# A change to a kernel

A Trainium2 kernel in Tile for eight cores. Each change is traced through the code before it is run; then its result is given, and at the end why.

## The inputs

From the reference program:

~~~python
D_MODEL = 2048
BATCH = 1
SEQ = 256
DEPTH = 1
HEAD_DIM = 128
A_HEADS = D_MODEL // (2 * HEAD_DIM)
A_WIDTH = A_HEADS * HEAD_DIM
DILATED_PAIRS = ((128, 1), (512, 4), (2048, 16))
BLK = 128
ROPE_THETA = 500000.0
A_ROT_DIM = HEAD_DIM // 4
B_HEADS = D_MODEL // (2 * HEAD_DIM)
MLA_Q_RANK = D_MODEL // 4
MLA_KV_RANK = D_MODEL // 4
MLA_NOPE = 128
MLA_ROPE = 64
MLA_V = 128
B_WIDTH = B_HEADS * MLA_V
MIX_WIDTH = A_WIDTH + B_WIDTH
IN_SPLITS = [A_WIDTH, 2 * A_WIDTH, 3 * A_WIDTH, 3 * A_WIDTH + MLA_Q_RANK,
             3 * A_WIDTH + MLA_Q_RANK + MLA_KV_RANK]
IN_COLS = 3 * A_WIDTH + MLA_Q_RANK + MLA_KV_RANK + MLA_ROPE
PEER_HEADS = 8
PEER_N_KEYS = 128
PEER_N_EXPERTS = PEER_N_KEYS ** 2
PEER_TOPK = 16
PEER_KEY_DIM = 256
PEER_CHUNK = 128
DN_ALPHA = (2 * DEPTH) ** 0.25
DN_BETA = (8 * DEPTH) ** -0.25
kernel_name = 'hybrid_dilated_mla_peer_block'
_first_inputs = setup_float32
_narrow_inputs = setup_float32
~~~

The reference program's inputs, by name, type and shape, before any split over the cores:

~~~text
x: bfloat16 [1, 256, 2048]
c: bfloat16 [1, 2048]
w_ada: bfloat16 [1, 2048, 12288]
b_ada: bfloat16 [1, 12288]
w_in: bfloat16 [1, 2048, 4160]
g_q_lat: bfloat16 [1, 512]
g_kv_lat: bfloat16 [1, 512]
w_uq: bfloat16 [1, 512, 1536]
w_uk: bfloat16 [1, 512, 1024]
w_uv: bfloat16 [1, 512, 1024]
g_out_a: bfloat16 [1, 1024]
g_out_b: bfloat16 [1, 1024]
w_o: bfloat16 [1, 2048, 2048]
ln1_g: bfloat16 [1, 2048]
ln1_b: bfloat16 [1, 2048]
w_pq: bfloat16 [1, 2048, 2048]
sub_key_1: bfloat16 [1, 128, 128]
sub_key_2: bfloat16 [1, 128, 128]
u_table: bfloat16 [1, 16384, 2048]
v_table: bfloat16 [1, 16384, 2048]
ln2_g: bfloat16 [1, 2048]
ln2_b: bfloat16 [1, 2048]
~~~

## The kernel

This version passes the check below. Parts that the changes do not touch are left out, as marked.

~~~python
import math
import ml_dtypes
import numpy as np
import concourse.bass as bass
from concourse import mybir
BF = mybir.dt.bfloat16
F32 = mybir.dt.float32
U32 = mybir.dt.uint32
ALU = mybir.AluOpType
ACTF = mybir.ActivationFunctionType
AX = mybir.AxisListType
G8 = [list(range(8))]
ALPHA = 2.0 ** 0.25
NEG = -1.0e30
SHARD8 = ("core_a", "core_b", "hbm")
def input_shard_spec():
    return {
        "u_table": (None, SHARD8, None),
        "v_table": (None, SHARD8, None),
        "w_pq": (None, None, SHARD8),
        "w_uq": (None, None, SHARD8),
        "w_uk": (None, None, SHARD8),
# ... lines 23 to 29 left out
def _constants():
# ... lines 31 to 35 left out
    rope[:32, 0] = np.cos(np.tile(inv_a, 2)[:, None] * t)
    rope[:32, 1] = np.sin(np.tile(inv_a, 2)[:, None] * t)
    rope[:, 2] = np.cos(np.tile(inv_b, 2)[:, None] * t)
    rope[:, 3] = np.sin(np.tile(inv_b, 2)[:, None] * t)
# ... lines 40 to 56 left out
    for i in range(32):
        pb[32 + i, i] = -1
        pb[i, 32 + i] = 1
    iota2 = np.broadcast_to(np.repeat(np.arange(128), 2)[None], (128, 256))
    mats = np.concatenate([eye, np.ones((128, 128)), pa, pb, iota2], 1).astype(bf)
    ioa = np.zeros((8, 128, 32), bf)
    for e in range(8):
        ioa[e] = np.repeat(np.arange(16) + 16 * e, 2)[None]
    io16 = np.broadcast_to(np.arange(16, dtype=np.float32)[None], (128, 16)).copy()
    return rope, masks, cmask, mats, ioa, io16
def kernel(tc, ins, outs):
    nc = tc.nc
    V, S, P, T = nc.vector, nc.scalar, nc.gpsimd, nc.tensor
# ... lines 70 to 76 left out
    pid = nc.sync.partition_id()
    dma = nc.sync.dma_start
    dma2 = nc.scalar.dma_start
    x = ins["x"][0]
    w_ada = ins["w_ada"][0]
    w_in = ins["w_in"][0]
    def dep(a, b, sync=True):
        tc.add_manual_dep(a.ins, b.ins.name, mybir.DependencyInfo(mybir.DependencyClass.Sync if sync else mybir.DependencyClass.NoSync, mybir.DependencyReason.DATA))
    chain = []
    bulk_depth = [3]
    def bulk(out, in_, depth=None):
        depth = depth or bulk_depth[0]
        ld = dma(out=out, in_=in_)
        if len(chain) >= depth:
            dep(ld, chain[-depth])
        chain.append(ld)
        return ld
    def gather(out_ap, in_ap, pattern):
        with tc.collective(replica_groups=G8, shared_outs=[out_ap], sems=1) as cc:
            inc = cc.remote_dma_broadcast_einops(out_ap, in_ap, remote_sem=cc.sems[0], repeat=pattern)
            cc.wait_inc(cc.sems[0], inc, acquire=[out_ap])
    def alltoall(out_ap, in_ap, pattern):
        with tc.collective(replica_groups=G8, shared_outs=[out_ap], sems=1) as cc:
            inc = cc.remote_dma_broadcast_einops(out_ap, in_ap, remote_sem=cc.sems[0], rearrange=pattern)
            cc.wait_inc(cc.sems[0], inc, acquire=[out_ap])
    from contextlib import ExitStack
    with ExitStack() as es:
        per = es.enter_context(tc.tile_pool(name="per", bufs=1))
        psp = es.enter_context(tc.psum_pool(name="ps", bufs=8))
        sm = es.enter_context(tc.tile_pool(name="sm", bufs=2))
        def bank(dt=F32):
            return psp.tile([128, 512 if dt == F32 else 1024], dt, tag="b", name="bk")
        def ptile(shape, dt, name):
            return per.tile(shape, dt, name=name)
        e1_cm = tc.tile_pool(name="e1", bufs=1)
        e1 = e1_cm.__enter__()
        ad_cm = tc.tile_pool(name="ad", bufs=1)
        ad = ad_cm.__enter__()
        e2_cm = tc.tile_pool(name="e2", bufs=1, side="right")
        ea = e2_cm.__enter__()
# ... lines 117 to 120 left out
        V.memset(eps6[:], 1e-6)
        def rsq(dst, src, eps, scale=1.0):
            S.activation(dst, src, ACTF.Ln, bias=eps[:], scale=scale)
            S.activation(dst, dst, ACTF.Exp, scale=-0.5)
        xt = [e1.tile([128, 2048], BF, name="xt%d" % i) for i in range(2)]
        cvec = ptile([16, 128], BF, "cvec")
# ... lines 127 to 132 left out
        for i in range(2):
            dma(out=xt[i][:], in_=x[i * 128:(i + 1) * 128])
        ada = {}
        def load_ada(m):
            w = ad.tile([128, 16, 256], BF, name="ada%d" % m, tag="ada%d" % {1: 0, 0: 1, 2: 2, 4: 0, 3: 1}[m])
            ada[m] = w
            for j in range(2):
                f = bulk if m > 1 else dma
                f(out=w[:, j * 8:(j + 1) * 8], in_=w_ada[j * 1024:(j + 1) * 1024, bass.ds(pid * 256 + m * 2048, 256)].rearrange("(k p) f -> p k f", p=128))
        load_ada(1)
# ... lines 143 to 150 left out
        bvec = ptile([6, 256], BF, "bvec")
        dma(out=bvec[:], in_=ins["b_ada"][0].rearrange("(m f) -> m f", m=6)[:, bass.ds(pid * 256, 256)])
        rope_t = ea.tile([64, 4, 256], F32, name="rope_t")
        masks = ea.tile([128, 2, 256], F32, name="masks")
        cmask = ea.tile([128, 2, 256], BF, name="cmask")
        def load_win(name, off, n, dyn=True):
            w = e1.tile([128, 16, n], BF, name=name)
            src = w_in[:, bass.ds(pid * n + off, n)] if dyn else w_in[:, off:off + n]
            for j in range(2):
                bulk(w[:, j * 8:(j + 1) * 8], src[j * 1024:(j + 1) * 1024].rearrange("(k p) f -> p k f", p=128))
            return w
        w_c = load_win("w_c", 3072, 128)
        w_uq = ea.tile([128, 4, 192], BF, name="w_uq")
        w_uk = ea.tile([128, 4, 128], BF, name="w_uk")
        w_uv = ea.tile([128, 4, 128], BF, name="w_uv")
# ... lines 166 to 175 left out
        xo = ea.tile([128, 2, 256], BF, name="xo")
        bulk(xo[:], x[:, bass.ds(pid * 256, 256)].rearrange("(i p) f -> p i f", p=128))
        def transpose(out_ap, in_ap):
            n = in_ap.shape[0]
            T.transpose(out_ap, in_ap, ident[0:n, 0:n])
# ... lines 181 to 184 left out
        th = ptile([128, 16], F32, "th")
        S.activation(th[:], cT[:], ACTF.Exp, scale=-1.0)
        V.tensor_scalar(th[:], th[:], 1.0, None, ALU.add)
        V.reciprocal(th[:], th[:])
# ... lines 189 to 192 left out
        def mod_cols(pm, col, m):
            for h in range(2):
                for k in range(16):
                    T.matmul(pm[:, 2 * (col + h):2 * (col + h) + 2], lhsT=ada[m][:, k, h * 128:(h + 1) * 128], rhs=cact[:, k], start=(k == 0), stop=(k == 15))
# ... lines 197 to 209 left out
        xnT = e1.tile([128, 16, 256], BF, name="xnT")
        hT = e1.tile([128, 16, 256], BF, name="hT")
        for i in range(2):
            st = sm.tile([128, 4, 6], F32, name="st")
            for j in range(4):
                V.bn_stats(st[:, j], xt[i][:, j * 512:(j + 1) * 512])
            mv = sm.tile([128, 2], F32, name="mv")
# ... lines 217 to 219 left out
            for g in range(2):
                pb = bank(BF)
                for k in range(8):
                    transpose(pb[:, k * 128:(k + 1) * 128], xt[i][:, (g * 8 + k) * 128:(g * 8 + k + 1) * 128])
                (V.tensor_copy if g else S.copy)(xnT[:, g * 8:g * 8 + 8, i * 128:(i + 1) * 128], pb[:].rearrange("p (k t) -> p k t", k=8))
        M1 = ptile([128, 8, 4], F32, "M1")
        gather(M1[:], mod1[:], "R p f -> S p R f")
        for k in range(16):
            sc, sh = M1[:, k // 2, 2 + k % 2:3 + k % 2], M1[:, k // 2, k % 2:1 + k % 2]
            if k % 3 == 2:
                S.activation(hT[:, k], xnT[:, k], ACTF.Identity, bias=sh, scale=sc)
            else:
                V.tensor_scalar(hT[:, k], xnT[:, k], sc, sh, ALU.mult, ALU.add)
        es.enter_context(tc.manual_schedule(engines={mybir.EngineType.PE, mybir.EngineType.DVE, mybir.EngineType.Activation}))
        def proj(out_ap, w, n=128):
            for k in range(16):
                T.matmul(out_ap, lhsT=w[:, k, 0:n], rhs=hT[:, k], start=(k == 0), stop=(k == 15))
        pc = bank()
        proj(pc[:, 0:256], w_c)
        cown = ea.tile([128, 256], F32, name="cown")
        V.tensor_copy(cown[:], pc[:, 0:256])
        call = ea.tile([128, 8, 256], F32, name="call")
        gather(call[:], cown[:], "R p f -> S p R f")
        bulk_depth[0] = 2
        load_ada(2)
        w_o = ea.tile([128, 16, 256], BF, name="w_o")
        for j in range(2):
            bulk(w_o[:, j * 8:(j + 1) * 8], ins["w_o"][0][j * 1024:(j + 1) * 1024].rearrange("(k p) f -> p k f", p=128))
        load_ada(4)
        load_ada(3)
        vT = ptile([128, 28], F32, "vT")
        pb = bank(BF)
        transpose(pb[:, 0:28], vec[:])
        V.tensor_copy(vT[:], pb[:, 0:28])
        w_uq32 = ea.tile([128, 4, 192], F32, name="w_uq32")
        w_uk32 = ea.tile([128, 4, 128], F32, name="w_uk32")
        for k in range(4):
            V.tensor_scalar(w_uk32[:, k], w_uk[:, k], vT[:, 8 + k:9 + k], None, ALU.mult)
        for k in range(4):
            V.tensor_scalar(w_uq32[:, k], w_uq[:, k], vT[:, 4 + k:5 + k], None, ALU.mult)
        lg_, lb_ = vT[:, 0:2], vT[:, 2:4]
        ident32 = ptile([128, 128], F32, "ident32")
        V.tensor_copy(ident32[:], ident)
# ... lines 263 to 266 left out
        IN = 1.0 / 2048
# ... lines 268 to 282 left out
        perm_b32 = ea.tile([64, 64], F32, name="perm_b32")
        V.tensor_copy(perm_b32[:], perm_b[0:64])
        def rope_fix(dst, raw, n, perm, cos, sin):
            w = raw.shape[-1]
            sw = bank()
            T.matmul(sw[0:n, 0:w], lhsT=perm[0:n, 0:n], rhs=raw[0:n], start=True, stop=True)
            t1 = ea.tile([n, w], F32, name="rp1", tag="rp1_%d" % w)
            t2 = ea.tile([n, w], F32, name="rp2", tag="rp2_%d" % w)
            r = w // 256
            cs = cos.unsqueeze(1).broadcast_to([n, r, 256])
            sn = sin.unsqueeze(1).broadcast_to([n, r, 256])
            V.tensor_tensor(t1[:].rearrange("p (r t) -> p r t", r=r), raw[0:n].rearrange("p (r t) -> p r t", r=r), cs, ALU.mult)
            V.tensor_tensor(t2[:].rearrange("p (r t) -> p r t", r=r), sw[0:n, 0:w].rearrange("p (r t) -> p r t", r=r), sn, ALU.mult)
            V.tensor_tensor(dst[0:n], t1[:], t2[:], ALU.add)
        qk = ea.tile([128, 512], BF, name="qk")
        pqk = bank()
        proj(pqk[:, 0:256], w_q)
        proj(pqk[:, 256:512], w_k)
        S.copy(qk[:], pqk[:])
        kn = ea.tile([128, 256], F32, name="kn")
        va = ea.tile([128, 2, 128], BF, name="va")
        qn = ea.tile([128, 256], F32, name="qn")
        qr = ea.tile([64, 256], F32, name="qr")
        kr = ea.tile([64, 256], F32, name="kr")
        rcol = ea.tile([128, 4], F32, name="rcol")
        vb = ea.tile([128, 2, 128], BF, name="vb")
        def score_b(ps, i, nk):
            T.matmul(ps, lhsT=qn[:, i * 128:(i + 1) * 128], rhs=kn[:, 0:nk], start=True, stop=False)
            T.matmul(ps, lhsT=qr[:, i * 128:(i + 1) * 128], rhs=kr[:, 0:nk], start=False, stop=True)
        def score_a(ps, i, nk):
            T.matmul(ps, lhsT=qk[:, i * 128:(i + 1) * 128], rhs=qk[:, 256:256 + nk], start=True, stop=True)
        BR = {"a": (score_a, masks, 128.0 ** -0.5, None, va), "b": (score_b, cmask, 192.0 ** -0.5, rcol, vb)}
        oT = [ea.tile([128, 2, 128], BF, name="oT%d" % i) for i in range(2)]
        G = [ea.tile([128, 8, 2, 128], BF, name="G%d" % i) for i in range(2)]
        ps_, lg_t, pe_t, mx_t, pt_t = {}, {}, {}, {}, {}
        def at_score(br, i):
            ps_[br, i] = bank()
            nk = (i + 1) * 128
            BR[br][0](ps_[br, i][:, 0:nk], i, nk)
        def at_max(br, i):
            _, mask, scale, rq, _ = BR[br]
            nk = (i + 1) * 128
            ps = ps_[br, i]
            lg = lg_t[br, i] = ea.tile([128, 256], F32, name="lg", tag="lg", bufs=4)
            if rq is None:
                V.tensor_tensor(lg[:, 0:nk], ps[:, 0:nk], mask[:, i, 0:nk], ALU.add)
            else:
                V.scalar_tensor_tensor(lg[:, 0:nk], ps[:, 0:nk], rq[:, i:i + 1], mask[:, i, 0:nk], ALU.mult, ALU.add)
            mx = mx_t[br, i] = ea.tile([128, 1], F32, name="mx", tag="mx", bufs=4)
            V.tensor_reduce(mx[:], lg[:, 0:nk], axis=AX.X, op=ALU.max)
            V.tensor_scalar(mx[:], mx[:], -scale, None, ALU.mult)
        def at_exp(br, i):
            scale = BR[br][2]
            nk = (i + 1) * 128
            pe = pe_t[br, i] = ea.tile([128, 256], BF, name="pe", tag="pe", bufs=4)
            l = ea.tile([128, 1], F32, name="l", tag="l", bufs=4)
            S.activation(pe[:, 0:nk], lg_t[br, i][:, 0:nk], ACTF.Exp, bias=mx_t[br, i][:], scale=scale, accum_out=l[:])
            V.reciprocal(l[:], l[:])
            V.tensor_scalar(pe[:, 0:nk], pe[:, 0:nk], l[:], None, ALU.mult)
        def at_tr(br, i):
            nk = (i + 1) * 128
            pb = bank(BF)
            for j in range(i + 1):
                transpose(pb[:, j * 128:(j + 1) * 128], pe_t[br, i][:, j * 128:(j + 1) * 128])
            pt = pt_t[br, i] = ea.tile([128, 2, 128], BF, name="pt", tag="pt", bufs=4)
            (V.tensor_copy if br == "b" else S.copy)(pt[:, 0:i + 1], pb[:, 0:nk].rearrange("p (j q) -> p j q", q=128))
        def at_out(br, i):
            vv = BR[br][4]
            po = bank()
            for j in range(i + 1):
                T.matmul(po[:, 0:128], lhsT=vv[:, j], rhs=pt_t[br, i][:, j], start=(j == 0), stop=(j == i))
            return (S.copy if br == "b" else V.tensor_copy)(oT[i][:, 1 if br == "b" else 0], po[:, 0:128])
        rope_fix(qk[:], qk[:], 32, perm_a, rope_t[0:32, 0], rope_t[0:32, 1])
        pn = bank()
        for k in range(4):
            T.matmul(pn[:, 256:512], lhsT=w_uk32[:, k], rhs=call[:, 4 + k], start=(k == 0), stop=(k == 3))
        csq = ea.tile([128, 8, 256], BF, name="csq")
        S.activation(csq[:, 4:8], call[:, 4:8], ACTF.Square)
        P.tensor_tensor(csq[:, 0:4], call[:, 0:4], call[:, 0:4], ALU.mult)
        ckb = ea.tile([128, 4, 256], BF, name="ckb")
# ... lines 363 to 368 left out
        at_max("a", 1)
        pss = bank()
        for k in range(4):
            T.matmul(pss[:, 0:256], lhsT=ones, rhs=csq[:, 4 + k], start=(k == 0), stop=(k == 3))
        rkb = ea.tile([128, 256], F32, name="rkb")
        rsq(rkb[:], pss[:, 0:256], eps6, 1.0 / 512)
        pqr = bank()
        for k in range(4):
            T.matmul(pqr[0:64, 0:256], lhsT=w_uq32[:, k, 128:192], rhs=call[:, k], start=(k == 0), stop=(k == 3))
        qr_raw = ea.tile([64, 256], F32, name="qr_raw")
        S.copy(qr_raw[:], pqr[0:64, 0:256])
        S.copy(qn[:], pn[:, 0:256])
        at_exp("a", 0)
        V.tensor_tensor(kn[:], pn[:, 256:512], rkb[:], ALU.mult)
        pr = bank()
        proj(pr[0:64, 0:256], w_kr, 64)
        kr_raw = ea.tile([64, 256], F32, name="kr_raw")
        S.copy(kr_raw[:], pr[0:64, 0:256])
        pst = bank()
        for w in range(2):
# ... lines 389 to 397 left out
        for i in range(2):
            for k in range(16):
                T.matmul(pv[:, i * 128:(i + 1) * 128], lhsT=hT[:, k, i * 128:(i + 1) * 128], rhs=w_v[:, k], start=(k == 0), stop=(k == 15))
        S.copy(va[:], pv[:, 0:256].rearrange("p (i e) -> p i e", i=2))
        at_tr("a", 0)
        at_exp("a", 1)
# ... lines 404 to 418 left out
        at_out("b", 0)
        gather(G[0][:].rearrange("p r b t -> p r (b t)"), oT[0][:].rearrange("p b t -> p (b t)"), "R p f -> S p R f")
        at_out("a", 1)
        at_tr("b", 1)
        at_out("b", 1)
        gather(G[1][:].rearrange("p r b t -> p r (b t)"), oT[1][:].rearrange("p b t -> p (b t)"), "R p f -> S p R f")
        mod2 = ptile([128, 3, 2], F32, "mod2")
        def mod_mm(ms):
            pm = bank()
            for n, m in enumerate(ms):
                mod_cols(pm, 2 * n, m)
            return pm
        def mod_ev(pm, n0, ms):
            w = 2 * len(ms)
            V.tensor_reduce(mod2[:, n0:n0 + len(ms)].rearrange("p m h -> p (m h)"), pm[:, 0:2 * w].rearrange("p (c a) -> p c a", a=2), axis=AX.X, op=ALU.add)
            for n, m in enumerate(ms):
                V.tensor_tensor(mod2[:, n0 + n], mod2[:, n0 + n], bada[:, m], ALU.add)
# ... lines 436 to 438 left out
        def own_vectors():
            V.tensor_tensor(gsv[:], lg_, s2v, ALU.mult)
            V.tensor_scalar(ccol[:, :, 0], gsv[:], -1.0, None, ALU.mult)
            V.tensor_tensor(ccol[:, :, 1], lb_, s2v, ALU.mult)
            V.tensor_copy(ccol[:, :, 2], s2v)
            V.tensor_copy(ccol[:, :, 3], e2v)
        xoT = ea.tile([128, 2, 256], F32, name="xoT")
        pb = bank(BF)
        for kk in range(2):
# ... lines 448 to 450 left out
        for k in range(16):
            if k % 3 == 2:
                S.activation(w_o[:, k], w_o[:, k], ACTF.Copy, scale=vT[:, 12 + k:13 + k])
            else:
                V.tensor_scalar(w_o[:, k], w_o[:, k], vT[:, 12 + k:13 + k], None, ALU.mult)
        UP = {}
        def u_tp(i):
            UP[i] = []
            for g in range(2):
                pb = bank(BF)
                for k in range(8):
                    transpose(pb[:, k * 128:(k + 1) * 128], uT[i][:, g * 8 + k])
                UP[i].append(pb)
        def u_te(i, engs):
            for g in range(2):
                dst = uT[i][:, g * 8:(g + 1) * 8]
                src = UP[i][g][:].rearrange("p (k e) -> p k e", k=8)
                (S.copy if engs[g] == "s" else V.tensor_copy)(dst, src)
        def u_transpose(i, engs="vs"):
            u_tp(i)
            u_te(i, engs)
        H = [ptile([128, 16, 128], BF, "H%d" % i) for i in range(2)]
        x1 = [ptile([128, 2, 128], F32, "x1_%d" % i) for i in range(2)]
        zs, SGs, PP, PSS = [], [], [], []
        CF = [(ptile([128, 7], F32, "cf%d" % i), ptile([128, 7], F32, "cg%d" % i)) for i in range(2)]
# ... lines 476 to 480 left out
        STT = V.scalar_tensor_tensor
        SQ, Z2 = {}, {}
        def mix_sq(hf):
            sq = ea.tile([128, 8, 256], BF, name="sq", tag="sq", bufs=2)
            Gf = G[hf][:].rearrange("p r b t -> p r (b t)")
            S.activation(sq[:, 0:3], Gf[:, 0:3], ACTF.Square)
            V.tensor_tensor(sq[:, 3:8], Gf[:, 3:8], Gf[:, 3:8], ALU.mult)
            SQ[hf] = sq
        def mix_mm(hf):
            sq = SQ[hf]
            pp = bank()
            for br in range(2):
                for kk in range(2):
                    o = pp[:, (br * 2 + kk) * 128:(br * 2 + kk + 1) * 128]
                    for h in range(8):
                        T.matmul(o, lhsT=w_o[:, br * 8 + h, kk * 128:(kk + 1) * 128], rhs=G[hf][:, h, br], start=(h == 0), stop=(h == 7))
            pss = bank()
            for h in range(8):
                T.matmul(pss[:, 0:256], lhsT=ones, rhs=sq[:, h], start=(h == 0), stop=(h == 7))
            PP.append(pp)
            PSS.append(pss)
        def mix_z(hf):
            rs = ea.tile([128, 2, 128], F32, name="rs", tag="rs", bufs=2)
            rsq(rs[:].rearrange("p b t -> p (b t)"), PSS[hf][:, 0:256], eps6, 1.0 / 1024)
            m = ea.tile([128, 2, 2, 128], F32, name="mm", tag="mm", bufs=2)
            V.tensor_tensor(m[:], PP[hf][:].rearrange("p (b k t) -> p b k t", b=2, k=2), rs[:].unsqueeze(2).broadcast_to([128, 2, 2, 128]), ALU.mult)
            V.tensor_tensor(m[:, 0], m[:, 0], m[:, 1], ALU.add)
            z = ea.tile([128, 2, 128], F32, name="z", tag="z", bufs=2)
            for kk in range(2):
                V.scalar_tensor_tensor(z[:, kk], m[:, 0, kk], g1v[:, kk:kk + 1], xoT[:, kk, hf * 128:(hf + 1) * 128], ALU.mult, ALU.add)
            z2 = ea.tile([128, 2, 128], F32, name="z2", tag="z2", bufs=2)
            S.activation(z2[:], z[:], ACTF.Square)
            zs.append(z)
            Z2[hf] = z2
        def mix_stats(hf):
            z, z2 = zs[hf], Z2[hf]
            pst = bank()
            for kk in range(2):
                T.matmul(pst[:, 0:4], lhsT=z[:, kk], rhs=rz[:, kk, 0:4], start=(kk == 0), stop=(kk == 1))
            for kk in range(2):
                T.matmul(pst[:, 4:6], lhsT=z2[:, kk], rhs=rz[:, kk, 4:6], start=(kk == 0), stop=(kk == 1))
            V.tensor_copy(pay[hf][:, 0:6], pst[:, 0:6])
            SG = ea.tile([128, 8, 11], F32, name="SG%d" % hf)
            gather(SG[:], pay[hf][:], "R p f -> S p R f")
            SGs.append(SG)
        def make_h2(hf):
            z, SG = zs[hf], SGs[hf]
            Tt = sm.tile([128, 11], F32, name="Tt")
            V.tensor_reduce(Tt[:], SG[:].rearrange("p r f -> p f r"), axis=AX.X, op=ALU.add)
            mu = Tt[:, 0:1]
            q = sm.tile([128, 12], F32, name="q")
            cf, cf2 = CF[hf]
            c = [q[:, j:j + 1] for j in range(12)]
            STT(c[0], mu, mu, Tt[:, 4:5], ALU.mult, ALU.subtract)
            V.tensor_scalar(c[0], c[0], 0.0, None, ALU.min)
            rsq(c[1], c[0], eps5, -1.0)
            zg = ea.tile([128, 2, 128], F32, name="zg", tag="zg", bufs=2)
            for kk in range(2):
                S.activation(zg[:, kk], z[:, kk], ACTF.Identity, scale=gsv[:, kk:kk + 1])
            STT(q[:, 2:5], Tt[:, 6:9], mu, Tt[:, 1:4], ALU.mult, ALU.subtract)
            STT(c[5], c[4], mu, Tt[:, 5:6], ALU.mult, ALU.add)
            r = c[1]
            STT(c[6], c[5], r, c[3], ALU.mult, ALU.subtract)
            STT(c[7], c[6], r, Tt[:, 10:11], ALU.mult, ALU.add)
            STT(c[8], c[2], r, Tt[:, 9:10], ALU.mult, ALU.subtract)
            STT(c[9], c[8], c[8], c[7], ALU.mult, ALU.subtract)
            V.tensor_scalar(c[9], c[9], 0.0, None, ALU.min)
            rsq(cf[:, 1:2], c[9], eps5, -1.0)
            r2 = cf[:, 1:2]
            V.tensor_tensor(cf2[:, 4:5], mu, r, ALU.mult)
            V.tensor_copy(cf2[:, 6:7], r)
            V.tensor_tensor(cf[:, 6:7], r, r2, ALU.mult)
            V.tensor_tensor(cf[:, 0:1], cf2[:, 4:5], r2, ALU.mult)
            V.tensor_tensor(cf[:, 2:3], c[8], r2, ALU.mult)
            pcf = bank()
            T.matmul(pcf[0:6, 0:128], lhsT=cf[:, 0:6], rhs=ident32[:], start=True, stop=True)
            cfT = sm.tile([6, 128], F32, name="cfT")
            S.copy(cfT[:], pcf[0:6, 0:128])
            pA = bank()
            T.matmul(pA[:, 0:128], lhsT=cf[:, 6:7].broadcast_to([128, 128]), rhs=ident32[:], start=True, stop=True)
            pcr = bank()
            for kk in range(2):
                T.matmul(pcr[:, kk * 128:(kk + 1) * 128], lhsT=rows[:, kk * 128:(kk + 1) * 128], rhs=cfT[:], start=True, stop=True)
            V.tensor_tensor(zg[:], zg[:], pA[:, 0:128].unsqueeze(1).broadcast_to([128, 2, 128]), ALU.mult)
            h2 = ea.tile([128, 2, 128], BF, name="h2", tag="h2", bufs=2)
            V.tensor_tensor(h2[:], zg[:], pcr[:, 0:256].rearrange("p (k t) -> p k t", k=2), ALU.add)
            gather(H[hf][:].rearrange("p (r k) t -> p r (k t)", r=8), h2[:].rearrange("p k t -> p (k t)"), "R p f -> S p R f")
        def make_x1(hf):
            z, cf2 = zs[hf], CF[hf][1]
            pcf = bank()
            T.matmul(pcf[0:6, 0:128], lhsT=cf2[:, 0:6], rhs=ident32[:], start=True, stop=True)
            cfT2 = sm.tile([6, 128], F32, name="cfT2")
            S.copy(cfT2[:], pcf[0:6, 0:128])
            pA = bank()
            T.matmul(pA[:, 0:128], lhsT=cf2[:, 6:7].broadcast_to([128, 128]), rhs=ident32[:], start=True, stop=True)
            pcr = bank()
            for kk in range(2):
                T.matmul(pcr[:, kk * 128:(kk + 1) * 128], lhsT=rows[:, kk * 128:(kk + 1) * 128], rhs=cfT2[:], start=True, stop=True)
            for kk in range(2):
                STT(x1[hf][:, kk], z[:, kk], lg_[:, kk:kk + 1], pA[:, 0:128], ALU.mult, ALU.mult)
            V.tensor_tensor(x1[hf][:], x1[hf][:], pcr[:, 0:256].rearrange("p (k t) -> p k t", k=2), ALU.add)
        pcn = bank()
        for kk in range(2):
# ... lines 584 to 589 left out
        pm43 = mod_mm((4, 3))
        ad_cm.__exit__(None, None, None)
        e1_cm.__exit__(None, None, None)
        u_cm = tc.tile_pool(name="u", bufs=1, reuse_waits="tile")
        up = u_cm.__enter__()
        uT = []
        w_pq = ptile([128, 16, 256], BF, "w_pq")
        sk = ptile([128, 2, 128], BF, "sk")
        uld = []
        for i in range(16):
            ut = up.tile([128, 16, 128], BF, name="uT%d" % i)
            uT.append(ut)
            for j in range(2):
                bulk(out=ut[:, j * 8:(j + 1) * 8].rearrange("p k e -> p (k e)"), in_=ins["u_table"][0][i * 128:(i + 1) * 128, j * 1024:(j + 1) * 1024])
            if i == 3:
                for j in range(2):
                    bulk(w_pq[:, j * 8:(j + 1) * 8], ins["w_pq"][0][j * 1024:(j + 1) * 1024].rearrange("(k p) f -> p k f", p=128))
                bulk(sk[:, 0], ins["sub_key_1"][0])
                bulk(sk[:, 1], ins["sub_key_2"][0])
        mix_z(0)
        mod_ev(pm43, 1, (4, 3))
        own_vectors()
        mix_sq(1)
        mix_stats(0)
        prow = bank()
        for kk in range(2):
            T.matmul(prow[0:6, kk * 128:(kk + 1) * 128], lhsT=ccol[:, kk], rhs=ident32[:], start=True, stop=True)
        rows = ptile([6, 256], F32, "rows")
        S.copy(rows[:], prow[0:6, 0:256])
        mix_mm(1)
        make_h2(0)
        u_tp(0)
        mix_z(1)
        u_te(0, "vs")
        mix_stats(1)
        u_transpose(1)
        skT = ptile([128, 2, 128], BF, "skT")
        pb = bank(BF)
        for i in range(2):
            transpose(pb[:, i * 128:(i + 1) * 128], sk[:, i])
        V.tensor_copy(skT[:], pb[:, 0:256].rearrange("p (a b) -> p a b", a=2))
        LA, GP, GEL, VT, WW, MM2, LN, IOA = [], [], [], [], [], [], [], []
        def query(hf):
            pq = bank()
            for e in range(2):
                for k in range(16):
                    T.matmul(pq[:, e * 128:(e + 1) * 128], lhsT=w_pq[:, k, e * 128:(e + 1) * 128], rhs=H[hf][:, k], start=(k == 0), stop=(k == 15))
            qT = sm.tile([128, 2, 128], BF, name="qT")
            S.copy(qT[:], pq[:, 0:256].rearrange("p (e t) -> p e t", e=2))
            pss = bank()
            for e in range(2):
                T.matmul(pss[:, e * 128:(e + 1) * 128], lhsT=qT[:, e], rhs=skT[:, e], start=True, stop=True)
            return pss
        def route_a(pss):
            v16 = sm.tile([128, 2, 16], F32, name="v16")
            i16 = sm.tile([128, 2, 16], U32, name="i16")
            ss = sm.tile([128, 256], F32, name="ss")
            S.copy(ss[:], pss[:, 0:256])
            def top16(vals, idx, src, tmp):
                V.max(vals[:, 0:8], src)
                V.max_index(idx[:, 0:8], vals[:, 0:8], src)
                V.match_replace(tmp, vals[:, 0:8], src, NEG)
                V.max(vals[:, 8:16], tmp)
                V.max_index(idx[:, 8:16], vals[:, 8:16], tmp)
            for e in range(2):
                tmp = sm.tile([128, 128], F32, name="tkt")
                top16(v16[:, e], i16[:, e], ss[:, e * 128:(e + 1) * 128], tmp[:])
            cand = sm.tile([128, 16, 16], F32, name="cand")
            V.tensor_tensor(cand[:], v16[:, 0].unsqueeze(2).broadcast_to([128, 16, 16]), v16[:, 1].unsqueeze(1).broadcast_to([128, 16, 16]), ALU.add)
            cv = sm.tile([128, 16], F32, name="cv")
            ci = sm.tile([128, 16], U32, name="ci")
            ctmp = sm.tile([128, 256], F32, name="ctmp")
            top16(cv[:], ci[:], cand[:].rearrange("p a b -> p (a b)"), ctmp[:])
            ncv = sm.tile([128, 1], F32, name="ncv")
            V.tensor_scalar(ncv[:], cv[:, 0:1], -1.0, None, ALU.mult)
            return v16, i16, cv, ci, ncv
        def route_b(rt):
            v16, i16, cv, ci, ncv = rt
            gs = sm.tile([128, 1], F32, name="gs")
            ge = sm.tile([128, 16], F32, name="ge")
            S.activation(ge[:], cv[:], ACTF.Exp, bias=ncv[:], accum_out=gs[:])
            ab = sm.tile([128, 2, 16], U32, name="ab")
            V.tensor_scalar(ab[:, 0], ci[:], 4, None, ALU.logical_shift_right)
            V.tensor_scalar(ab[:, 1], ci[:], 15, None, ALU.bitwise_and)
            abf = sm.tile([128, 2, 16], F32, name="abf")
            V.tensor_copy(abf[:], ab[:])
            i16f = sm.tile([128, 2, 16], F32, name="i16f")
            V.tensor_copy(i16f[:], i16[:])
            pk = sm.tile([128, 3, 16], BF, name="pk")
            for e in range(2):
                eq = sm.tile([128, 16, 16], F32, name="eq")
                V.tensor_tensor(eq[:], abf[:, e].unsqueeze(2).broadcast_to([128, 16, 16]), IOA[1][:].unsqueeze(1).broadcast_to([128, 16, 16]), ALU.is_equal)
                V.tensor_tensor(eq[:], eq[:], i16f[:, e].unsqueeze(1).broadcast_to([128, 16, 16]), ALU.mult)
                V.tensor_reduce(pk[:, e], eq[:], axis=AX.X, op=ALU.max)
            V.reciprocal(gs[:], gs[:])
            V.tensor_scalar(pk[:, 2], ge[:], gs[:], None, ALU.mult)
            return pk
        def route_send(hf, pk):
            pb = bank(BF)
            for c in range(3):
                transpose(pb[0:16, c * 128:(c + 1) * 128], pk[:, c])
            ikt = LA[0].tile([16, 384], BF, name="ikt%d" % hf)
            V.tensor_copy(ikt[:], pb[0:16, 0:384])
            ik = LA[0].tile([128, 384], BF, name="ik%d" % hf)
            gather(ik[:], ikt[:], "R p f -> S (R p) f")
            return ik
        PU = {}
        def expert_in(hf, g):
            pu = bank()
            for ii in range(4):
                i = g * 4 + ii
                for k in range(16):
                    T.matmul(pu[:, ii * 128:(ii + 1) * 128], lhsT=uT[i][:, k], rhs=H[hf][:, k], start=(k == 0), stop=(k == 15))
            PU[hf, g] = pu
        def act(hf, g):
            pu = PU[hf, g]
            S.activation(GEL[hf][:, g * 4:g * 4 + 4].rearrange("p i t -> p (i t)"), pu[:], ACTF.Gelu)
        AB = {}
        def onehot_a(hf, ik):
            A = LA[0].tile([128, 64, 16, 2], BF, name="A", tag="A")
            i1 = ik[:, 0:128].rearrange("p (g t) -> p g t", t=2).unsqueeze(2).broadcast_to([128, 64, 16, 2])
            gg = ik[:, 256:384].rearrange("p (g t) -> p g t", t=2).unsqueeze(2).broadcast_to([128, 64, 16, 2])
            ioab = IOA[0][:].rearrange("p (i t) -> p i t", t=2).unsqueeze(1).broadcast_to([128, 64, 16, 2])
            V.tensor_tensor(A[:], ioab, i1, ALU.is_equal)
            V.tensor_tensor(A[:], A[:], gg, ALU.mult)
            AB[hf] = (A, ik)
        def onehot_b(hf, c, ik):
                B = LA[0].tile([128, 16, 128, 2], BF, name="B%d" % hf, tag="B", bufs=2)
                i2 = ik[:, 128 + c * 32:128 + (c + 1) * 32].rearrange("p (g t) -> p g t", t=2).unsqueeze(2).broadcast_to([128, 16, 128, 2])
                V.tensor_tensor(B[:], iota2.unsqueeze(1).broadcast_to([128, 16, 128, 2]), i2, ALU.is_equal)
                return B
        def gates(hf, c, B):
                A = AB[hf][0]
                pg = bank()
                pgv = pg[:].rearrange("p (i t) -> p i t", i=16)
                for t in range(32):
                    T.matmul(pgv[:, :, t], lhsT=B[:, t // 2, :, t % 2], rhs=A[:, c * 16 + t // 2, :, t % 2], start=True, stop=True)
                V.tensor_tensor(WW[hf][:, :, c * 32:(c + 1) * 32], pgv, GEL[hf][:, :, c * 32:(c + 1) * 32], ALU.mult)
        SF = [[None, None], [None, None]]
        RF = [[None, None], [None, None]]
        def expert_out(hf, kk, g):
            if g == 0:
                SF[hf][kk] = GP[0].tile([128, 8, 128], BF, name="SF", tag="SF", bufs=2)
                RF[hf][kk] = GP[0].tile([128, 8, 128], BF, name="RF", tag="RF", bufs=4)
            s = SF[hf][kk]
            pw = bank()
            for j in range(4):
                k = (g * 4 + j) * 2 + kk
                for i in range(16):
                    T.matmul(pw[:, j * 128:(j + 1) * 128], lhsT=VT[i][:, k * 128:(k + 1) * 128], rhs=WW[hf][:, i], start=(i == 0), stop=(i == 15))
            first = None
            for j in range(4):
                k = (g * 4 + j) * 2 + kk
                if j % 2:
                    S.activation(s[:, g * 4 + j], pw[:, j * 128:(j + 1) * 128], ACTF.Copy, scale=MM2[0][:, k:k + 1])
                else:
                    e = V.tensor_scalar(s[:, g * 4 + j], pw[:, j * 128:(j + 1) * 128], MM2[0][:, k:k + 1], None, ALU.mult)
                    first = first or e
            if g == 1:
                alltoall(RF[hf][kk][:], s[:].rearrange("p s f -> p (s f)"), "R p (S f) -> S p R f")
            return first
        def final(hf):
            py = bank()
            for kk in range(2):
                o = py[:, kk * 128:(kk + 1) * 128]
                T.matmul(o, lhsT=x1[hf][:, kk], rhs=aid32[:], start=True, stop=False)
                for r in range(8):
                    T.matmul(o, lhsT=RF[hf][kk][:, r], rhs=ident, start=False, stop=(r == 7))
            st = GP[0].tile([128, 6], F32, name="yst", tag="yst", bufs=2)
            V.bn_stats(st[:], py[:, 0:256])
            SY = GP[0].tile([128, 8, 6], F32, name="SY", tag="SY", bufs=2)
            gather(SY[:], st[:], "R p f -> S p R f")
            mv = sm.tile([128, 2], F32, name="mvf")
            V.bn_aggr(mv[:], SY[:])
            rsq(mv[:, 1:2], mv[:, 1:2], eps5)
            t = GP[0].tile([128, 256], F32, name="ft", tag="ft", bufs=2)
            V.scalar_tensor_tensor(t[:], py[:, 0:256], mv[:, 0:1], LN[0][:], ALU.subtract, ALU.mult)
            yo = GP[0].tile([128, 256], BF, name="yo", tag="yo", bufs=2)
            yi = V.scalar_tensor_tensor(yo[:], t[:], mv[:, 1:2], LN[1][:], ALU.mult, ALU.add)
            YG = GP[0].tile([128, 8, 256], BF, name="YG", tag="YG", bufs=2)
            gather(YG[:], yo[:], "R p f -> S p R f")
            dma(out=outs[0][0, hf * 128:(hf + 1) * 128], in_=YG[:].rearrange("p r f -> p (r f)"))
            return yi
        ioa = ptile([128, 32], BF, "ioa")
        dma(out=ioa[:], in_=ioa_d[bass.ds(pid, 1)].rearrange("e p f -> (e p) f"))
        io16 = ptile([128, 16], F32, "io16")
        dma(out=io16[:], in_=io16_d[:])
        IOA.extend((ioa, io16))
        pss = query(0)
        u_transpose(2)
        make_h2(1)
        ra0 = route_a(pss)
        u_transpose(3, "ss")
        make_x1(0)
        make_x1(1)
        e2_cm.__exit__(None, None, None)
        la = es.enter_context(tc.tile_pool(name="late", bufs=1, side="right", reuse_waits="tile"))
        ada5 = la.tile([128, 16, 256], BF, name="ada5", tag="B", bufs=2)
        for j in range(2):
            bulk(ada5[:, j * 8:(j + 1) * 8], w_ada[j * 1024:(j + 1) * 1024, bass.ds(pid * 256 + 5 * 2048, 256)].rearrange("(k p) f -> p k f", p=128))
        ada[5] = ada5
        lnG = ptile([128, 256], BF, "lnG")
        lnB = ptile([128, 256], BF, "lnB")
        bulk(lnG[:], ins["ln2_g"][0:1].broadcast_to([128, 256]))
        bulk(lnB[:], ins["ln2_b"][0:1].broadcast_to([128, 256]))
        vt = []
        for i in range(16):
            w = la.tile([128, 2048], BF, name="vt%d" % i)
            bulk(w[:], ins["v_table"][0][i * 128:(i + 1) * 128])
            vt.append(w)
        VT.extend(vt)
        LA.append(la)
        LN.extend((lnG, lnB))
        gel = [la.tile([128, 16, 128], BF, name="gel%d" % i) for i in range(2)]
        GEL.extend(gel)
        W = [la.tile([128, 16, 128], BF, name="W0"), None]
        WW.extend(W)
        expert_in(0, 0)
        u_transpose(4, "ss")
        u_transpose(5, "ss")
        pss = query(1)
        rb0 = route_b(ra0)
        u_transpose(6, "ss")
        u_transpose(7, "ss")
        expert_in(0, 1)
        ra1 = route_a(pss)
        u_transpose(8, "ss")
        u_transpose(9, "ss")
        ik0 = route_send(0, rb0)
        u_transpose(10, "ss")
        u_transpose(11, "ss")
        expert_in(0, 2)
        rb1 = route_b(ra1)
        act(0, 0)
        act(0, 1)
        act(0, 2)
        u_transpose(12, "ss")
        u_transpose(13, "ss")
        u_transpose(14, "ss")
        u_transpose(15, "ss")
        expert_in(0, 3)
        act(0, 3)
        onehot_a(0, ik0)
        ik1 = route_send(1, rb1)
        pm = bank()
        mod_cols(pm, 0, 5)
        mod5 = ptile([128, 2], F32, "mod5")
        V.tensor_reduce(mod5[:], pm[:, 0:4].rearrange("p (c a) -> p c a", a=2), axis=AX.X, op=ALU.add)
        V.tensor_tensor(mod5[:], mod5[:], bada[:, 5], ALU.add)
        M2 = ptile([128, 16], F32, "M2")
        MM2.append(M2)
        gather(M2[:].rearrange("p (r k) -> p r k", k=2), mod5[:], "R p f -> S p R f")
        Bs = [onehot_b(0, 0, ik0), onehot_b(0, 1, ik0)]
        expert_in(1, 0)
        act(1, 0)
        gates(0, 0, Bs[0])
        Bs.append(onehot_b(0, 2, ik0))
        expert_in(1, 1)
        act(1, 1)
        gates(0, 1, Bs[1])
        Bs.append(onehot_b(0, 3, ik0))
        expert_in(1, 2)
        act(1, 2)
        gates(0, 2, Bs[2])
        B1 = [onehot_b(1, 0, ik1)]
        expert_in(1, 3)
        act(1, 3)
        tc.keep_in_program_order(S.preload_act_table_set("natural_log_exp_and_others"))
        gates(0, 3, Bs[3])
        u_cm.__exit__(None, None, None)
        gp = es.enter_context(tc.tile_pool(name="g", bufs=1, reuse_waits="tile"))
        GP.append(gp)
        WW[1] = gp.tile([128, 16, 128], BF, name="W1")
        onehot_a(1, ik1)
        B1.append(onehot_b(1, 1, ik1))
        expert_out(0, 0, 0)
        expert_out(0, 0, 1)
        gates(1, 0, B1[0])
        B1.append(onehot_b(1, 2, ik1))
        gates(1, 1, B1[1])
        B1.append(onehot_b(1, 3, ik1))
        expert_out(0, 1, 0)
        gates(1, 2, B1[2])
        gates(1, 3, B1[3])
        expert_out(0, 1, 1)
        expert_out(1, 0, 0)
        yo = final(0)
        expert_out(1, 0, 1)
        first = expert_out(1, 1, 0)
        expert_out(1, 1, 1)
        final(1)
~~~

## The check

Each version is built for the chip and then run in the instruction-level simulator with its race detector on. The run must end, and the outputs must be finite and agree with the reference within bounds. A version can fail by a data race, a semaphore race, a deadlock, NaN or inf, wrong values, a read of memory that it has not written, or a refusal by the build. The simulator fills memory that was never written with NaN and refuses most reads of bytes that still belong to an earlier tile. Tile gives a tile its slot at its first write; tiles of one tag take their slots in the order in which the code first writes them, while other ready work may be reordered; a deadlock over slots is found when the kernel is built.

## Change 1, to the kernel above

~~~diff
--- before.py
+++ after.py
@@ -240,7 +240,7 @@
         V.tensor_copy(cown[:], pc[:, 0:256])
         call = ea.tile([128, 8, 256], F32, name="call")
         gather(call[:], cown[:], "R p f -> S p R f")
-        bulk_depth[0] = 2
+        bulk_depth[0] = 3
         load_ada(2)
         w_o = ea.tile([128, 16, 256], BF, name="w_o")
         for j in range(2):
@@ -505,7 +505,7 @@
             m = ea.tile([128, 2, 2, 128], F32, name="mm", tag="mm", bufs=2)
             V.tensor_tensor(m[:], PP[hf][:].rearrange("p (b k t) -> p b k t", b=2, k=2), rs[:].unsqueeze(2).broadcast_to([128, 2, 2, 128]), ALU.mult)
             V.tensor_tensor(m[:, 0], m[:, 0], m[:, 1], ALU.add)
-            z = ea.tile([128, 2, 128], F32, name="z", tag="z", bufs=2)
+            z = ptile([128, 2, 128], F32, "z%d" % hf)
             for kk in range(2):
                 V.scalar_tensor_tensor(z[:, kk], m[:, 0, kk], g1v[:, kk:kk + 1], xoT[:, kk, hf * 128:(hf + 1) * 128], ALU.mult, ALU.add)
             z2 = ea.tile([128, 2, 128], F32, name="z2", tag="z2", bufs=2)
@@ -606,6 +606,7 @@
                     bulk(w_pq[:, j * 8:(j + 1) * 8], ins["w_pq"][0][j * 1024:(j + 1) * 1024].rearrange("(k p) f -> p k f", p=128))
                 bulk(sk[:, 0], ins["sub_key_1"][0])
                 bulk(sk[:, 1], ins["sub_key_2"][0])
+        u_tp(0)
         mix_z(0)
         mod_ev(pm43, 1, (4, 3))
         own_vectors()
@@ -618,11 +619,11 @@
         S.copy(rows[:], prow[0:6, 0:256])
         mix_mm(1)
         make_h2(0)
-        u_tp(0)
         mix_z(1)
         u_te(0, "vs")
         mix_stats(1)
         u_transpose(1)
+        u_transpose(2)
         skT = ptile([128, 2, 128], BF, "skT")
         pb = bank(BF)
         for i in range(2):
@@ -639,12 +640,12 @@
             pss = bank()
             for e in range(2):
                 T.matmul(pss[:, e * 128:(e + 1) * 128], lhsT=qT[:, e], rhs=skT[:, e], start=True, stop=True)
-            return pss
-        def route_a(pss):
+            ss = sm.tile([128, 256], F32, name="ss")
+            S.copy(ss[:], pss[:, 0:256])
+            return ss
+        def route_a(ss):
             v16 = sm.tile([128, 2, 16], F32, name="v16")
             i16 = sm.tile([128, 2, 16], U32, name="i16")
-            ss = sm.tile([128, 256], F32, name="ss")
-            S.copy(ss[:], pss[:, 0:256])
             def top16(vals, idx, src, tmp):
                 V.max(vals[:, 0:8], src)
                 V.max_index(idx[:, 0:8], vals[:, 0:8], src)
@@ -694,13 +695,14 @@
             gather(ik[:], ikt[:], "R p f -> S (R p) f")
             return ik
         PU = {}
-        def expert_in(hf, g):
-            pu = bank()
-            for ii in range(4):
+        def expert_in(hf, g, sub=range(4)):
+            if (hf, g) not in PU:
+                PU[hf, g] = bank()
+            pu = PU[hf, g]
+            for ii in sub:
                 i = g * 4 + ii
                 for k in range(16):
                     T.matmul(pu[:, ii * 128:(ii + 1) * 128], lhsT=uT[i][:, k], rhs=H[hf][:, k], start=(k == 0), stop=(k == 15))
-            PU[hf, g] = pu
         def act(hf, g):
             pu = PU[hf, g]
             S.activation(GEL[hf][:, g * 4:g * 4 + 4].rearrange("p i t -> p (i t)"), pu[:], ACTF.Gelu)
@@ -737,17 +739,10 @@
                 k = (g * 4 + j) * 2 + kk
                 for i in range(16):
                     T.matmul(pw[:, j * 128:(j + 1) * 128], lhsT=VT[i][:, k * 128:(k + 1) * 128], rhs=WW[hf][:, i], start=(i == 0), stop=(i == 15))
-            first = None
-            for j in range(4):
-                k = (g * 4 + j) * 2 + kk
-                if j % 2:
-                    S.activation(s[:, g * 4 + j], pw[:, j * 128:(j + 1) * 128], ACTF.Copy, scale=MM2[0][:, k:k + 1])
-                else:
-                    e = V.tensor_scalar(s[:, g * 4 + j], pw[:, j * 128:(j + 1) * 128], MM2[0][:, k:k + 1], None, ALU.mult)
-                    first = first or e
+            sc = MM2[0][:].rearrange("p (r k) -> p r k", k=2)[:, g * 4:g * 4 + 4, kk].unsqueeze(2).broadcast_to([128, 4, 128])
+            V.tensor_tensor(s[:, g * 4:g * 4 + 4], pw[:].rearrange("p (j t) -> p j t", j=4), sc, ALU.mult)
             if g == 1:
                 alltoall(RF[hf][kk][:], s[:].rearrange("p s f -> p (s f)"), "R p (S f) -> S p R f")
-            return first
         def final(hf):
             py = bank()
             for kk in range(2):
@@ -767,21 +762,24 @@
             yo = GP[0].tile([128, 256], BF, name="yo", tag="yo", bufs=2)
             yi = V.scalar_tensor_tensor(yo[:], t[:], mv[:, 1:2], LN[1][:], ALU.mult, ALU.add)
             YG = GP[0].tile([128, 8, 256], BF, name="YG", tag="YG", bufs=2)
-            gather(YG[:], yo[:], "R p f -> S p R f")
-            dma(out=outs[0][0, hf * 128:(hf + 1) * 128], in_=YG[:].rearrange("p r f -> p (r f)"))
+            n = 2 if hf else 1
+            w = 128 // n
+            for c in range(n):
+                sl = slice(c * w, (c + 1) * w)
+                gather(YG[sl], yo[sl], "R p f -> S p R f")
+                dma(out=outs[0][0, hf * 128 + c * w:hf * 128 + (c + 1) * w], in_=YG[sl].rearrange("p r f -> p (r f)"))
             return yi
         ioa = ptile([128, 32], BF, "ioa")
         dma(out=ioa[:], in_=ioa_d[bass.ds(pid, 1)].rearrange("e p f -> (e p) f"))
         io16 = ptile([128, 16], F32, "io16")
         dma(out=io16[:], in_=io16_d[:])
         IOA.extend((ioa, io16))
-        pss = query(0)
-        u_transpose(2)
+        ss0 = query(0)
+        u_tp(3)
         make_h2(1)
-        ra0 = route_a(pss)
-        u_transpose(3, "ss")
-        make_x1(0)
-        make_x1(1)
+        u_te(3, "vs")
+        ra0 = route_a(ss0)
+        u_transpose(4, "ss")
         e2_cm.__exit__(None, None, None)
         la = es.enter_context(tc.tile_pool(name="late", bufs=1, side="right", reuse_waits="tile"))
         ada5 = la.tile([128, 16, 256], BF, name="ada5", tag="B", bufs=2)
@@ -805,14 +803,15 @@
         W = [la.tile([128, 16, 128], BF, name="W0"), None]
         WW.extend(W)
         expert_in(0, 0)
-        u_transpose(4, "ss")
         u_transpose(5, "ss")
-        pss = query(1)
+        ss1 = query(1)
+        u_transpose(6, "ss")
         rb0 = route_b(ra0)
-        u_transpose(6, "ss")
-        u_transpose(7, "ss")
+        u_transpose(7, "vs")
+        make_x1(0)
         expert_in(0, 1)
-        ra1 = route_a(pss)
+        make_x1(1)
+        ra1 = route_a(ss1)
         u_transpose(8, "ss")
         u_transpose(9, "ss")
         ik0 = route_send(0, rb0)
@@ -820,17 +819,6 @@
         u_transpose(11, "ss")
         expert_in(0, 2)
         rb1 = route_b(ra1)
-        act(0, 0)
-        act(0, 1)
-        act(0, 2)
-        u_transpose(12, "ss")
-        u_transpose(13, "ss")
-        u_transpose(14, "ss")
-        u_transpose(15, "ss")
-        expert_in(0, 3)
-        act(0, 3)
-        onehot_a(0, ik0)
-        ik1 = route_send(1, rb1)
         pm = bank()
         mod_cols(pm, 0, 5)
         mod5 = ptile([128, 2], F32, "mod5")
@@ -839,6 +827,17 @@
         M2 = ptile([128, 16], F32, "M2")
         MM2.append(M2)
         gather(M2[:].rearrange("p (r k) -> p r k", k=2), mod5[:], "R p f -> S p R f")
+        u_transpose(12, "vs")
+        act(0, 0)
+        act(0, 1)
+        u_transpose(13, "vs")
+        act(0, 2)
+        ik1 = route_send(1, rb1)
+        onehot_a(0, ik0)
+        u_transpose(14, "ss")
+        u_transpose(15, "ss")
+        expert_in(0, 3)
+        act(0, 3)
         Bs = [onehot_b(0, 0, ik0), onehot_b(0, 1, ik0)]
         expert_in(1, 0)
         act(1, 0)
@@ -851,11 +850,11 @@
         expert_in(1, 2)
         act(1, 2)
         gates(0, 2, Bs[2])
+        gates(0, 3, Bs[3])
         B1 = [onehot_b(1, 0, ik1)]
         expert_in(1, 3)
         act(1, 3)
         tc.keep_in_program_order(S.preload_act_table_set("natural_log_exp_and_others"))
-        gates(0, 3, Bs[3])
         u_cm.__exit__(None, None, None)
         gp = es.enter_context(tc.tile_pool(name="g", bufs=1, reuse_waits="tile"))
         GP.append(gp)
@@ -875,6 +874,6 @@
         expert_out(1, 0, 0)
         yo = final(0)
         expert_out(1, 0, 1)
-        first = expert_out(1, 1, 0)
+        expert_out(1, 1, 0)
         expert_out(1, 1, 1)
         final(1)
~~~

### Trace

1. Hunks in order.
 - `bulk_depth[0] = 3`: bulk loads wait on the third-last load, not the second-last.
 - `z` moves from pool `ea` (tag "z", two slots) to `per` (tags z0, z1).
 - `u_tp(0)` moves ahead of `mix_z(0)`: two PSUM banks are held longer. `u_transpose(2)` moves up.
 - `query` copies its scores into `ss` (pool `sm`) and returns that; `route_a` takes it.
 - `expert_in` gets `sub` and creates its bank on first use.
 - `expert_out`: one `V.tensor_tensor` replaces four scaled copies per bank.
 - `final`: for hf=1 the YG gather and store go in two halves of 64 partitions.
 - `u_tp(3)` goes around `make_h2(1)`; `make_x1` moves past the exit of `e2`.
 - The mod5/M2 block, the acts, `route_send(1)` and `onehot_a(0)` are reordered; `gates(0, 3)` moves before `B1[0]`.
 - `first` is dropped.

2. Depth 3. `if len(chain) >= depth: dep(ld, chain[-depth])`. Load n waits on load n-3. The same depth served the first loads through `bulk_depth = [3]`. The edge only throttles; the written tiles keep their own dependencies. `load_ada(4)` reuses tag ada0 of `ada[1]`, and `load_ada(3)` reuses ada1 of `ada[0]`; Tile makes those wait on the slot releases whatever the depth. No byte is protected by the chain alone.

3. `z` in `per`. Does anything after `e2_cm.__exit__` read a tile of `ea`? `make_x1` reads `z` (now `per`), `cf2` (`CF`, ptile), `ident32` (ptile), `rows` (ptile), `lg_` (a slice of `vT`, ptile), and writes `cfT2` in `sm` and `x1` (ptile). `route_a(ss0)` comes before the exit, and its later readers use `sm`. `make_h2(1)`, which reads SG, zg and `gsv`, stays before the exit. Without the `z` move, this would be a read of released bytes; `z = ptile([128, 2, 128], F32, "z%d" % hf)` closes it.

4. Space. `per` grows by 2 × 1024 = 2048 B; `ea` loses as much, so the early phases are even. The late phase, in bytes per partition:
 - late: B 2×8192 = 16384, A 4096, vt 16×4096 = 65536, gel 8192, W0 4096, ikt and ik 4×768 = 3072; sum 101376.
 - u: 16×4096 = 65536.
 - sm: `ss`, `cand`, `ctmp`, `eq` 4096; qT, cfT, cfT2, tkt 2048; v16, i16, ab, abf, i16f 640; the rest about 500; about 7284, twice 14568.
 - per, printed: H 8192, w_pq 8192, x1 2048, z 2048, rows 1024, lnG and lnB 1024, ident32 512, sk and skT 1024, vT/cvec/bvec/th/M1 about 1072, small ones about 300; about 25436.

 Sum 206916. The limit on trn2 that the Trainium skill's SBUF page gives is about 208 KiB, 212992. About 6 KB remain for ptiles whose lines are left out; the constants matrix (at most 768 bf16 columns, 1536 B) and a [128,128] fp32 `aid32` (512 B) bring it to about 4 KB left. It appears to fit, but the exact total rests on left-out lines.

5. `u_tp(0)` early: can the PSUM slots deadlock? Eight banks, all tag "b". PE, DVE and Activation run in program order under `manual_schedule`, so the live count along the program decides.
 - At `u_tp(0)`: PP0, PSS0, pm43, plus two: 5, perhaps 6 with `pcn`, whose evacuation is left out.
 - `mix_z(0)` frees PP0 and PSS0; `mod_ev` frees pm43. `mix_stats(0)` takes pst and frees it by `V.tensor_copy(pay[hf]...)`; prow is freed by `S.copy(rows...)`.
 - `mix_mm(1)` takes two: UP 2 + 2 = 4. `make_h2(0)` takes pcf, pA, pcr: at most 7.
 - `mix_z(1)` and `u_te(0)` free four.

 Peak is at most 7. If slots rotated strictly, however, pcr would be the ninth allocation counted from UP[0][0] and would wait on `u_te(0)`, which stands behind pcr's reader on DVE: a cycle. Is allocation a rotation? Slots come from a free pool. The kernel before the change also held `PU[0, 0]` across `u_transpose(4)`, `(5)`, `query(1)`, `(6)` and `(7)`, ten allocations, and was built. The cycle does not arise.

6. Does `u_tp(0)` stall PE on something behind it? It reads uT[0], loaded into space of `ad` or `e1`. The readers of those tiles, such as projections, transposes and `mod_mm((4, 3))`, are all issued before. `mod_ev` afterwards reads only pm43 and `bada`. The load can complete without any later PE, DVE or Activation instruction.

7. Later banks. `u_tp(3)` 2 + `make_h2(1)` 3: at most 5. Around `make_x1(1)`: PU00, PU01 plus 3: at most 5. At `mod_cols(pm, 0, 5)`: PU00 to PU02 plus pm = 4; pm is freed by `V.tensor_reduce(mod5...)`. At `u_transpose(12)`: 5. At `route_send(1)`: act(0,0) to act(0,2) have freed theirs. At `expert_in(0, 3)`: one plus whatever transposes drain. All are below 8.

8. `query`/`route_a`. `ss` has tag "ss" with two slots in `sm`; ss0 and ss1 are two tiles. `S.copy(ss[:], pss[:, 0:256])` writes all 256 columns before `top16` reads them. The earlier name `pss` for the result of `query` has no remaining reader. `rb0` reads ra0, and `ra1` takes the second slots. Closed.

9. `expert_in` with default `sub`: first call (0,0) makes a bank and writes columns 0 to 511 from uT[0..3]; (0,1) uses uT[4..7], of which 7 is evacuated by `u_transpose(7, "vs")` just before; (0,3) uses 12..15, all transposed ahead of it. Each key occurs once, and each 128-column group finishes its sixteen matmuls before the next starts, so a later `start` clearing bits hurts no open sum.

10. `expert_out`. `sc` is M2 viewed [128,8,2], sliced to [128,4] at kk, broadcast to [128,4,128]. Entry j is column (g*4+j)*2+kk, the old `k`. For g=1, kk=1, j=3: r=7, column 15. One operand is in PSUM, the other in SBUF; the Trainium skill's PSUM page allows one PSUM tensor input. Shapes of out, pw view and `sc` agree at [128,4,128]. M2 is written by its gather, now earlier. Both halves of `s` are written before `alltoall` at g=1. `first` has no reader in the printed end.

11. `final(1)`. n=2, w=64: c=0 is partitions 0..63, rows 128..191; c=1 is 64..127, rows 192..255. Does the second gather race with the store of the first half? Remote writes land on partitions 64..127, the store reads 0..63: disjoint. Each gather has its own `tc.collective(... sems=1)` and acquires exactly its `out_ap`, so each store waits on its own half. YG has two slots, so hf=1 does not overwrite hf=0's. For hf=0 the slice covers all 128 partitions. All cores issue the same order. The pattern leaves p free, and `ikt` already gathers 16 partitions.

12. Tag B. Order: ada5, Bs0, Bs1 (takes ada5's slot after `mod_cols`, now earlier), Bs2 after gates(0,0), Bs3 after gates(0,1), B1[0] after gates(0,2) freed Bs2, B1[1] after gates(0,3). Tag A has one slot: `onehot_a(1)` follows gates(0,3). GEL[0] columns are complete at act(0,3) before gates(0,0). `gates(0, 3)` uses no activation function, so its place against the preload is free.

13. Weighing. No fault was followed to an end. The riskiest new access is `make_x1` reading `z` after `ea` is closed, closed by the `ptile` line. Remaining doubt is the 2048 B growth near the SBUF limit, and the two-part collective on one tile. The forecast is a pass.

Verdict before the run: it passes the check (chance of passing: 78 in 100).

### Result

The version passed the check.

## Why change 1 passed

A near version deadlocked:

~~~text
concourse.bass_interp.DeadlockException: Deadlock detected!
Tile bk_1847 (needed by I-1848, InstMatmult from kernel.py::180) is waiting for a slot of tag 'b' of pool 'ps' (bufs=8); all of that tag's slots are held by bk_1347, bk_1531, bk_1676, bk_1731, bk_1733, bk_1739, bk_1827, bk_1836.
If the tiles on a line above must be live at the same time, raise bufs= for their tag or give some of them another tag.
Core 0, ins I-1301, BassTilePoolBoundary (release boundary of pool e2) from kernel.py::782 deadlocked waiting for instruction I-1736, InstTensorScalarPtr from kernel.py::580 to complete in instruction I-1301
[cut]
~~~

From that version to this one (the hunks that bear on the fault; 3 others are left out):

~~~diff
--- before.py
+++ after.py
@@ -506,5 +506,5 @@
             V.tensor_tensor(m[:], PP[hf][:].rearrange("p (b k t) -> p b k t", b=2, k=2), rs[:].unsqueeze(2).broadcast_to([128, 2, 2, 128]), ALU.mult)
             V.tensor_tensor(m[:, 0], m[:, 0], m[:, 1], ALU.add)
-            z = ea.tile([128, 2, 128], F32, name="z", tag="z", bufs=2)
+            z = ptile([128, 2, 128], F32, "z%d" % hf)
             for kk in range(2):
                 V.scalar_tensor_tensor(z[:, kk], m[:, 0, kk], g1v[:, kk:kk + 1], xoT[:, kk, hf * 128:(hf + 1) * 128], ALU.mult, ALU.add)
@@ -804,11 +805,12 @@
         expert_in(0, 0)
         u_transpose(5, "ss")
+        ss1 = query(1)
         u_transpose(6, "ss")
-        u_transpose(7, "ss")
-        pss = query(1)
         rb0 = route_b(ra0)
+        u_transpose(7, "vs")
+        make_x1(0)
         expert_in(0, 1)
-        make_x1(0)
-        ra1 = route_a(pss)
+        make_x1(1)
+        ra1 = route_a(ss1)
         u_transpose(8, "ss")
         u_transpose(9, "ss")
@@ -816,18 +818,6 @@
         u_transpose(10, "ss")
         u_transpose(11, "ss")
-        make_x1(1)
         expert_in(0, 2)
         rb1 = route_b(ra1)
-        act(0, 0)
-        act(0, 1)
-        u_transpose(12, "ss")
-        u_transpose(13, "ss")
-        act(0, 2)
-        u_transpose(14, "ss")
-        u_transpose(15, "ss")
-        expert_in(0, 3)
-        act(0, 3)
-        onehot_a(0, ik0)
-        ik1 = route_send(1, rb1)
         pm = bank()
         mod_cols(pm, 0, 5)
~~~

The easiest place to break is `make_x1`, which now runs after `e2_cm.__exit__`. `z = ptile([128, 2, 128], F32, "z%d" % hf)` puts its input in `per`, so `make_x1` no longer holds back the release of `e2`.

In the near version `z` is an `ea` tile. The message shows the rule: the release boundary I-1301 of pool e2 waits for I-1736, an InstTensorScalarPtr from line 580, which is `STT(x1[hf][:, kk], z[:, kk], ...)`. Tiles and instructions share one count (bk_1847, I-1848). Counted along the near version's order, bk_1731 and bk_1733 are `pA` and `pcr` of `make_x1(1)`, so I-1736 is its first STT. There `make_x1(1)` stands after `ik0 = route_send(0, rb0)`, whose `V.tensor_copy(ikt[:], ...)` writes a tile of the late pool, which takes over e2's space. By the same count bk_1676, which is still held, is the bank that this copy reads, so the copy had not run. DVE runs in program order, so the copy waits for the boundary, the boundary for the STT, and the STT for the copy. The acts, which write late-pool `GEL`, stall too, so expert banks are not freed. PE runs on until all eight slots of tag 'b' are held and the transpose needing bk_1847 stops.

This version also puts `make_x1(1)` ahead of `route_send(0, rb0)`; by the code that order alone would seem to break the DVE link (not run). The old kernel was protected because `make_x1` stood before the exit. Tile finds this at build, so nothing reaches a chip.

The trace in hindsight. The forecast was right. Step 3 decided it and found the right line, but for a wrong cause: "this would be a read of released bytes" is false. The release waits for the later reader of `z`, and with the near version's order the result is a build deadlock.

Step 7's live counts (at most 5) are right by program order, but they leave out that `act` and `route_send` write late-pool tiles, which can wait on the e2 boundary. That wait, not the count, filled the eight slots in the near version. Step 5's premise that "the live count along the program decides" is therefore false as a general rule.

The sums in step 4 recount to 206916. Steps 4 and 5 rested partly on left-out lines, and step 6 on a guess about which space uT[0] takes. The pass settles the space doubt and the two-part gather for the checker.

To carry over. When a reader is moved past the exit of its input's pool, check that the input lives elsewhere. Otherwise the pool's release waits for that reader, so look for an earlier instruction on the reader's in-order engine that writes a tile of the pool taking over the space.
